# A change to a kernel

A Trainium2 kernel in raw Bass. Each change is traced through the code before it is run; then its result is given, and at the end why.

## The inputs

From the reference program:

~~~python
D_MODEL = 1024
BATCH = 1
SEQ = 256
DEPTH = 1
DEC_BATCH = 8
DEC_SEQ = 1
PAST_LEN = 1024
PAGE_SIZE = 128
HEAD_DIM = 64
A_HEADS = 8
A_WIDTH = A_HEADS * HEAD_DIM
A_DECAY_RANK = 64
A_ICLR_RANK = 64
A_GATE_RANK = 128
A_GN_EPS = 64e-5
B_HEADS = 8
B_KV_HEADS = 2
B_GROUP = B_HEADS // B_KV_HEADS
B_WIDTH = B_HEADS * HEAD_DIM
KV_WIDTH = B_KV_HEADS * HEAD_DIM
CMP_BLOCK = 32
CMP_HIDDEN = 128
SEL_BLOCK = 64
SEL_RATIO = SEL_BLOCK // CMP_BLOCK
TOP_N = 16
WINDOW = 512
Q_BLOCK = 128
FORCE_SCORE = 1e4
N_BUCKETS = 32
MAX_EXACT = N_BUCKETS // 2
MAX_DISTANCE = 1024
N_EXPERTS = 32
TOP_K = 4
D_FF = 1024
SWIGLU_ALPHA = 1.702
SWIGLU_LIMIT = 7.0
MOE_CHUNK = 128
NORM_EPS = 1e-6
NEG_INF = -1e30
A_COLS = (A_WIDTH, A_WIDTH, A_WIDTH, A_DECAY_RANK, A_ICLR_RANK, A_GATE_RANK)
A_PROJ = 3 * A_WIDTH + A_DECAY_RANK + A_ICLR_RANK + A_GATE_RANK
B_PROJ = B_WIDTH + 6 * KV_WIDTH + 3 * B_HEADS
GATE_PROJ = 2 * D_MODEL
MIX_COLS = (A_PROJ, B_PROJ, GATE_PROJ)
~~~

The reference program's inputs, by name, type and shape:

~~~text
x_prompt: float32 [1, 256, 1024]
x_sample: float32 [8, 1, 1024]
cache_cmp_kv: float32 [1, 80, 128, 2, 2, 64]
cache_sel_kv: float32 [1, 80, 128, 2, 2, 64]
state_win_kv: float32 [1, 8, 512, 2, 2, 64]
state_rwkv: float32 [1, 8, 8, 64, 64]
state_rwkv_shift: float32 [1, 8, 1792]
page_table: int32 [8, 8]
norm_attn: float32 [1, 1024]
w_in: float32 [1, 1024, 5144]
mu_shift: float32 [1, 1792]
w0: float32 [1, 512]
w_decay_up: float32 [1, 64, 512]
a0: float32 [1, 512]
w_iclr_up: float32 [1, 64, 512]
w_gate_up: float32 [1, 128, 512]
k_k: float32 [1, 512]
k_a: float32 [1, 512]
r_k: float32 [1, 8, 64]
ln_x_w: float32 [1, 512]
ln_x_b: float32 [1, 512]
pe_cmp_k: float32 [1, 32, 64]
pe_cmp_v: float32 [1, 32, 64]
w_cmp_k1: float32 [1, 2048, 128]
w_cmp_k2: float32 [1, 128, 64]
w_cmp_v1: float32 [1, 2048, 128]
w_cmp_v2: float32 [1, 128, 64]
rel_bias: float32 [32, 8]
w_br_a: float32 [1, 512, 1024]
w_br_b: float32 [1, 512, 1024]
w_out: float32 [1, 1024, 1024]
norm_ffn: float32 [1, 1024]
w_router: float32 [1, 1024, 32]
b_router: float32 [1, 32]
w_up: float32 [1, 32, 1024, 2048]
b_up: float32 [1, 32, 2048]
w_down: float32 [1, 32, 1024, 1024]
b_down: float32 [1, 32, 1024]
norm_final: float32 [1024]
~~~

## The kernel

This version passes the check below. Parts that the changes do not touch are left out, as marked.

~~~python
import math
from contextlib import ExitStack
import numpy as np
import concourse.bass as bass
from concourse import mybir
F32 = mybir.dt.float32
BF16 = mybir.dt.bfloat16
I32 = mybir.dt.int32
U32 = mybir.dt.uint32
ALU = mybir.AluOpType
ACT = mybir.ActivationFunctionType
AX = mybir.AxisListType.X
P = 128
D = 1024
KD = D // P
TP, TS = 256, 8
T = TP + TS
TILES = [(0, P), (P, P), (TP, TS)]
# ... lines 19 to 24 left out
NORM_EPS, GN_EPS = 1e-6, 64e-5
NPAGE, PAGE, NB = 8, 128, 8
PAST = NPAGE * PAGE
NEG = -1e30
SCALE = HD ** -0.5
NEXP, TOPK, FF = 32, 4, 1024
# ... lines 31 to 33 left out
SLOTS = 64
MORE = 16
# ... lines 36 to 42 left out
NPRM = _r
# ... lines 44 to 78 left out
def build(nc, a, o, scratch):
    ctx = ExitStack()
    with ctx:
        stage_sems = []
        def sem(name, lasting=False):
            s = nc.alloc_semaphore(name)
            if not lasting:
                stage_sems.append(s)
            return s
# ... lines 88 to 91 left out
        def sb(stack, name, shape, dt=F32, side=None):
            return stack.enter_context(nc.sbuf_tensor(name, shape, dt, side=side))
        def at(name, shape, place, dt=F32):
            return nc.alloc_sbuf_tensor_at(name, shape, dt, offset=place)
        class Signal:
            def __init__(self, name, lasting=False):
                self.sem, self.n = sem(name, lasting), 0
        def stepper(eng, chain):
            def step(ins, signal=None):
                s = signal or chain
                s.n += 1
                ins.then_inc(s.sem, 1)
                eng.wait_ge(s.sem, s.n)
            return step
        act_chain, dve_chain, pool_chain = (Signal(n + "_step", lasting=True) for n in ("act", "dve", "pool"))
        psum = ctx.enter_context(nc.psum_tensor("bank", [P, 8, 512], F32))
# ... lines 108 to 112 left out
        gain = sb(ctx, "ffn_gain", [P, D])
        R = {}
        after = P
# ... lines 116 to 140 left out
        def slot_of(k):
            return pairs[k // 2][:, k % 2, :]
# ... lines 143 to 176 left out
        def cmp_weights(sp, dst, late, done, paced=False):
# ... lines 178 to 218 left out
        def project(ps, ar, q, wc, av, br, vt, ktt, r, k, v):
            with nc.Block() as block, ExitStack() as st:
                hT = C["hT"]
                w = sb(st, "w_group", [P, 3, KD, 256])
                rows = sb(st, "prm_rows", [NPRM, P])
                ss = sb(st, "square_sums", [P, 3])
# ... lines 225 to 245 left out
                sq, ms, root, xn_ok = sem("squares"), sem("mean_squares"), sem("roots"), sem("xn_ready")
# ... lines 247 to 300 left out
                def _(act):
# ... lines 302 to 309 left out
                    def squares(i, t):
                        n = TILES[t][1]
                        sq_tmp = flat(br)[:, 0:D] if i % 2 == 0 else flat(br)[:, D:2 * D]
                        act.wait_ge(x_in[t], 16)
                        if i == 2:
                            act.wait_ge(sq, 1)
                        nc.scalar.activation(sq_tmp[0:n], x[0:n, t, :], ACT.Square, accum_out=ss[0:n, t:t + 1]).then_inc(sq, 1)
                    def rooted(i, t):
                        n = TILES[t][1]
                        act.wait_ge(ms, i + 1)
                        nc.scalar.activation(ss[0:n, t:t + 1], ss[0:n, t:t + 1], ACT.Sqrt).then_inc(root, 1)
# ... lines 321 to 376 left out
                def _(dve):
# ... lines 378 to 380 left out
                    def mean(i, t):
                        n = TILES[t][1]
                        dve.wait_ge(sq, i + 1)
                        ts_(ss[0:n, t:t + 1], ss[0:n, t:t + 1], 1.0 / D, NORM_EPS, ALU.mult, ALU.add).then_inc(ms, 1)
                    def scaled(i, t):
                        n = TILES[t][1]
                        dve.wait_ge(root, i + 1)
                        step(nc.vector.reciprocal(ss[0:n, t:t + 1], ss[0:n, t:t + 1]))
                        ts_(x[0:n, t, :], x[0:n, t, :], ss[0:n, t:t + 1], None, ALU.mult).then_inc(xn_ok, 1)
# ... lines 390 to 470 left out
                def _(pe):
# ... lines 472 to 533 left out
                    for i in range(6):
                        t0, n = TILES[i // 2]
# ... lines 536 to 566 left out
        def rwkv_chunks(ar, q, bk, wc, av, br, vt, ktt, r, v):
            with nc.Block() as block, ExitStack() as st:
                L, X, Y, AK, RK = (sb(st, "m_" + n, [P, 16, HD]) for n in ("L", "X", "Y", "AK", "RK"))
# ... lines 570 to 576 left out
                n, half = TS * 8, HD // 2
                sS, vec, val, s_in, wkv_out = (C[z] for z in ("sS", "vec", "val", "s_in", "wkv_out"))
                m_c, m_a, m_b = sem("at_bt_done"), sem("bt_rows_done"), sem("kt_rows_done")
                l_ok, y_ok, x_ok, rb_ok, ak_ok, rk_ok = (Signal("m_%s_ready" % z) for z in ("L", "Y", "X", "RB", "AK", "RK"))
# ... lines 581 to 584 left out
                nd, ne, sd, s_ok = sem("add_done"), sem("add_ready"), sem("step_done"), Signal("state_ready")
# ... lines 586 to 592 left out
                def _(sp):
                    heads = lambda t: t.rearrange("b (h d) -> (b h) d", h=8)
                    rows = lambda t, i: t.rearrange("b h i j -> (b h) (i j)")[:, half * HD * i:half * HD * (i + 1)]
# ... lines 596 to 646 left out
                def _(dve):
# ... lines 648 to 650 left out
                    pair = lambda b, j: psum[:, b:b + 2, :].rearrange("p a (m c f) -> p (a m) c f", m=4, c=2)[:, :, j, :]
# ... lines 652 to 706 left out
                def _(pe):
# ... lines 708 to 775 left out
                    def added(lo, lh, rh, start, ok):
# ... lines 777 to 801 left out
                    for c in range(1, 4):
# ... lines 803 to 807 left out
                        for m in range(4):
                            for gs in halves_of:
                                lo = HD * (4 * (c % 2) + m)
# ... lines 811 to 814 left out
                        for m in range(4):
                            for gs in halves_of:
                                lo = HD * (4 * (c % 2) + m)
# ... lines 818 to 829 left out
        def attend():
            with ExitStack() as st:
                sel = sb(st, "sel_rows", [P, NB, 2, 4, 256])
                rows = sb(st, "sel_row_ids", [P, 16], U32)
# ... lines 834 to 849 left out
        def compress(sel, rows, qg, yb, B0, B1, gtok, bin_):
            with nc.Block() as block, ExitStack() as st:
# ... lines 852 to 861 left out
                n_h, half = TS * 8, HD // 2
# ... lines 863 to 865 left out
                eps = sb(st, "gn_eps", [P, 1])
                sqr, aff, eps_ok = (sem("gn_" + z) for z in ("squares", "affine", "eps"))
# ... lines 868 to 896 left out
                    b = scratch["bias"].tensor
# ... lines 898 to 926 left out
                def _(act):
# ... lines 928 to 956 left out
                    for kv in range(2):
                        for g in range(2):
                            nc.scalar.activation(gl[:, kv, g, :], banks[4 + 2 * kv + g][:, 0:T], ACT.Gelu_apprx_tanh,
                                                 bias=peb[:, kv:kv + 1]).then_inc(gl_ok, 1)
# ... lines 961 to 1109 left out
        def attend_prompt(sel, rows, qg, yb, B0, B1, gtok, sc_, sel_in, bin_):
            with nc.Block() as block, ExitStack() as st:
# ... lines 1112 to 1130 left out
                def _(sp):
# ... lines 1132 to 1136 left out
                    sp.dma_start(sc_["bias"], bass.AP(scratch["bias"].tensor, ZERO, [[0, 16], [NX, 8], [1, PAST + 1]])).then_inc(sc_["in"], 16)
                    sp.wait_ge(cin, 16)
                @block.gpsimd
                def _(pool):
# ... lines 1141 to 1150 left out
                    for s in range(NB):
                        pool.wait_ge(mtd, s + 1)
                        for c in range(2):
                            pool.indirect_dma_start(sel[:, s, c].rearrange("p r n -> p (r n)"), None, src,
                                                    bass.IndirectOffsetOnAxis(ap=rows[:, 2 * s + c:2 * s + c + 1], axis=0)).then_inc(sel_in[s], 16)
                @block.scalar
                def _(act):
                    def gate(t):
                        act.wait_ge(mtd, t + 1)
                        nc.scalar.activation(gT[:, t, :], gate_bank(t)[:, 0:T], ACT.Tanh, scale=0.5).then_inc(mte, 1)
# ... lines 1161 to 1165 left out
                    for i, (h, tt) in enumerate(units):
                        nk = P * (tt + 1)
                        act.wait_ge(se_, i + 1)
                        for br in range(2):
                            ins = nc.scalar.activation(s_sb[:, i % 2, br, 0:nk], s_sb[:, i % 2, br, 0:nk], ACT.Exp,
                                                       bias=mx[:, i, br:br + 1], accum_out=den[:, i, br:br + 1])
# ... lines 1172 to 1177 left out
                        nc.scalar.activation(pTs[:, i % 2, 0:2 * nk], banks[2 + i % 2][:, 0:2 * nk], ACT.Copy).then_inc(te, 1)
                    gate(tile_beside[15])
                @block.vector
                def _(dve):
# ... lines 1182 to 1207 left out
                    def scores(i):
                        h, tt = units[i]
                        nk = P * (tt + 1)
                        bias = (B0, B1)[tt][:, h, ::-1][:, None, :].to_broadcast([P, 2, nk])
# ... lines 1212 to 1242 left out
                def _(pe):
# ... lines 1244 to 1314 left out
                    for i in range(16):
                        lo, n = (0, KD) if i < 8 else (KD // 2 * (i % 2), KD // 2)
# ... lines 1317 to 1323 left out
        def attend_samples(sel, qg, yb, B1, sc_, sel_in, br_in):
            with nc.Block() as block, ExitStack() as st:
                Q, bias, const, c_in = (sc_[z] for z in ("Q", "bias", "const", "in"))
# ... lines 1327 to 1336 left out
                ss, sw, PTc = b1[:, 0:PAST + 1], b1[:, PAST + 1:PAST + 514], b1[:, PAST + 514:PAST + 514 + P]
# ... lines 1338 to 1351 left out
                sexp, ptd, pte_a, pte_d, pv, y_ok, yt, ybt, ybe = (
                    sem("s_" + n) for n in ("exp", "p_turned", "pT_act", "pT_dve", "pv", "y_ready", "y_turned", "yb_turned", "yb_ready"))
# ... lines 1354 to 1372 left out
                def _(act):
# ... lines 1374 to 1377 left out
                    for u in by_act:
# ... lines 1379 to 1382 left out
                        if u == 5:
                            act.wait_ge(cx, 1)
                            nc.scalar.activation(sc[:], sc[:], ACT.Exp, bias=mx[:, 0:1], accum_out=den[:, 0:1]).then_inc(cexp, 1)
                    act.wait_ge(sx, 1)
                    nc.scalar.activation(ss, ss, ACT.Exp, bias=mx[:, 1:2], accum_out=den[:, 1:2]).then_inc(sexp, 1)
                    act.wait_ge(sx, 2)
                    nc.scalar.activation(sw, sw, ACT.Exp, bias=mx[:, 2:3], accum_out=den[:, 2:3]).then_inc(sexp, 1)
# ... lines 1390 to 1396 left out
                def _(dve):
# ... lines 1398 to 1466 left out
                    nc.vector.reduce_sum(y[:], parts.rearrange("p a d -> p d a"), axis=AX).then_inc(y_ok, 1)
                @block.tensor
                def _(pe):
# ... lines 1470 to 1473 left out
                    mmul(banks[0][:, 2 * P:2 * P + 24], one_b, sc_["gtok"][0:TS, 2, :], start=True, stop=True).then_inc(own_d, 1)
# ... lines 1475 to 1555 left out
                    pe.wait_ge(y_ok, 1)
# ... lines 1557 to 1559 left out
        def merge(sel, br_in):
            with nc.Block() as block, ExitStack() as st:
# ... lines 1562 to 1606 left out
                def _(act):
                    nc.scalar.activation(root_w[:], ident[:, 0:1], ACT.Sqrt)
                    for m in range(KD):
                        act.wait_ge(od, m + 1)
                        nc.scalar.activation(xT[:, m, :], banks[m % 2][:, 0:T], ACT.Copy, scale=0.5).then_inc(oe, 1)
                    act.wait_ge(partd, 1)
                    nc.scalar.activation(part[:, 0, :], banks[2][:, 0:T], ACT.Copy).then_inc(part_a, 1)
# ... lines 1614 to 1674 left out
        B, S = {}, {}
# ... lines 1676 to 1693 left out
        def route(st):
# ... lines 1695 to 1698 left out
            ss, top_d = sb(st, "ffn_ss", [P, 3]), sb(st, "top_below", [P, 3, TOPK])
# ... lines 1700 to 1720 left out
            ms, root, h_ok, td, te, lgd, rkd = (sem("rt_" + n) for n in (
                "ms", "root", "h_ready", "turned", "x_ready", "logits", "ranks"))
            more_ok, more_tab, more_rows = (sem("rt_more_" + n) for n in ("cells", "table", "rows"))
            own_ok, first_d, first_ok = (sem("rt_first_" + n) for n in ("pick", "summed", "rows"))
# ... lines 1725 to 1729 left out
            def act_routes(act):
                act.wait_ge(ms, 2)
                nc.scalar.activation(ss[:], ss[:], ACT.Sqrt).then_inc(root, 1)
                nc.scalar.activation(warm[:], ident[:, 0:1], ACT.Exp)
                def rows_out(i):
                    t, n, cols = i // 2, TILES[i // 2][1], slice(512 * (i % 2), 512 * (i % 2) + 512)
                    act.wait_ge(td, i + 1)
                    nc.scalar.activation(x[0:n, t, cols], row_banks[i][0:n, :], ACT.Copy).then_inc(te, 1)
                    if i == 0:
                        act.wait_ge(rst_ok, 1)
                    nc.scalar.activation(h[0:n, t, cols], row_banks[i][0:n, :], ACT.Copy, scale=ss[0:n, t:t + 1]).then_inc(h_ok, 1)
                    if i % 2:
                        t0 = TILES[t][0]
                        act.wait_ge(h_ok, i + 1)
                        act.dma_start(scratch["h"][t0:t0 + n, :], h[0:n, t, :]).then_inc(S["rows_stored"], 16)
# ... lines 1745 to 1751 left out
                nc.scalar.activation(B["x0"], banks[4], ACT.Copy).then_inc(first_ok, 1)
            def dve_routes(dve):
# ... lines 1754 to 1761 left out
                ts_(ss[:, 0:2], means(0, 2, P), NORM_EPS, None, ALU.add).then_inc(ms, 1)
                ts_(ss[0:TS, 2:3], means(2, 3, TS), NORM_EPS, None, ALU.add).then_inc(ms, 1)
                dve.wait_ge(root, 1)
                nc.vector.reciprocal(ss[:], ss[:]).then_inc(rst_ok, 1)
# ... lines 1766 to 1800 left out
                dve.wait_ge(S["x_turned"], 1)
# ... lines 1802 to 1856 left out
            def pool_routes_more(pool):
                pool.wait_ge(more_rows, 1)
            def pe_routes_more(pe):
# ... lines 1860 to 1866 left out
            def pe_routes(pe):
# ... lines 1868 to 1874 left out
                for i in range(6):
                    t0, n = TILES[i // 2]
# ... lines 1877 to 1907 left out
                mm.then_inc(S["x_turned"], 1)
# ... lines 1909 to 1917 left out
        def expert_tiles(B, S, st, sp_routes, pool_routes, act_routes, dve_routes, pe_routes, gains, dve_routes_more, pool_routes_more, pe_routes_more):
            early_banks = ((2, 7), (2, 4), (0, 2), (0, 3), (1, 5), (1, 6))
            late_banks = ((2, 4), (2, 2), (0, 3), (0, 5), (1, 0), (1, 1))
            LATE = 16
            linear_ok = sem("ex_linear_ready")
            root_in = sb(st, "root_table", [P, 1])
            names = ("w", "x_in", "x_turned", "xT", "up", "g", "lin", "sig", "l", "h", "h_turned", "hT", "down", "y_ready", "comb", "idx", "pick", "tw", "back", "added")
            w_in, x_in, x_turned, xT_ready, up_done, g_ready, lin_ready, sig_ready, l_ok, h_ready, h_turned, hT_ready, \
# ... lines 1926 to 1944 stand in the diff
                    sp_routes(sp)
                    def up(e, wait, parts=range(4), first_free=False):
                        for q in parts:
                            if first_free and q == 0:
                                sp.wait_ge(S["up_used"], 1)
                            elif wait and q < 3:
                                sp.wait_ge(S["up_used"], 3 * (e - 1) + q + 1)
                            elif wait:
                                sp.wait_ge(S["up_done"], e)
                            sp.dma_start(pairs[q][:],
                                         a["w_up"][0][bass.ds(e, 1), 256 * q:256 * q + 256, :].rearrange("e (p c) n -> (e p) c n", c=2)
                                         ).then_inc(ring_in[2 * q], 16)
                    def down(e, half, wait):
                        for j in range(2):
                            slot = 8 + 4 * half + 2 * j
                            if wait and j < 1:
                                sp.wait_ge(S["down_used"], 1 * (e - 2) + j + 1)
                            elif wait:
                                sp.wait_ge(S["down_done"], e - 1)
                            sp.dma_start(pairs[slot // 2][:],
                                         a["w_down"][0][bass.ds(e, 1), 512 * j:512 * j + 512, :].rearrange("e (p b c) n -> (e p) b (c n)", b=2, c=2)
                                         ).then_inc(ring_in[slot], 16)
                    up(1, True, (1, 2, 3))
                    up(2, True, first_free=True)
# ... lines 1969 to 1978 stand in the diff
                        for k in range(8):
# ... lines 1980 to 1989 stand in the diff
                    sp.wait_ge(win_copied, 16)
                    sp.wait_ge(outs.sem, outs.n)
                @block.gpsimd
                def _(pool):
                    step = stepper(pool, pool_chain)
                    last_row = pool.to_reg(2 * T - 1)
                    def gather(e, n, wait):
                        if wait:
                            pool.wait_ge(S["x_in"], 16 * (e - 1))
                        nc.gpsimd.tensor_copy(B["si"][:], src_row[:, bass.ds(e, 1)]).then_inc(S["idx"], 1)
                        pool.wait_ge(S["idx"], n)
                        if wait:
                            pool.wait_ge(S["x_turned"], e)
                        pool.nop(nofuse=True)
                        pool.indirect_dma_start(B["xg"][:], None, halves(scratch["h"]), bass.IndirectOffsetOnAxis(ap=B["si"][:, 0:1], axis=0),
                                                bounds_check=last_row, oob_is_err=False).then_inc(S["x_in"], 16)
                    pool_routes(pool)
# ... lines 2007 to 2013 stand in the diff
                        pool.wait_ge(idx, c + 1)
                        if not first:
                            pool.wait_ge(x_turned, c)
                        pool.nop(nofuse=True)
# ... lines 2018 to 2025 stand in the diff
                    def turned_h(e):
                        act.wait_ge(S["h_turned"], e + 1)
                        nc.scalar.activation(B["hT"][:].rearrange("p a b -> p (a b)"), banks[7][:], ACT.Copy).then_inc(S["hT_ready"], 1)
                    def sigmoid(e):
                        act.wait_ge(S["g_ready"], e + 1)
                        nc.scalar.activation(B["sig"][:], B["g"][:], ACT.Sigmoid, scale=1.702).then_inc(S["sig_ready"], 1)
                    def rows(e, wait):
                        act.wait_ge(S["down_done"], e + 1)
                        if wait:
                            act.wait_ge(S["comb"], 3 * e)
                        nc.scalar.activation(B["y"][:], banks[4][:], ACT.Copy).then_inc(S["y_ready"], 1)
                    sigmoid(0)
                    turned_h(0)
                    sigmoid(1)
                    rows(0, False)
                    with act.Fori(2, LATE) as e:
                        turned_h(e - 1)
                        sigmoid(e)
# ... lines 2044 to 2056 stand in the diff
                        nc.scalar.activation(B["sig"][:], B["g"][:], ACT.Sigmoid, scale=1.702).then_inc(sig_ready, 1)
                        act.wait_ge(h_turned, c + 1)
                        copy(B["hT"][:].rearrange("p a b -> p (a b)"), banks[7]).then_inc(hT_ready, 1)
# ... lines 2060 to 2079 stand in the diff
                    dve_routes(dve)
                    def gained_x(e):
                        dve.wait_ge(S["x_turned"], e + 1)
                        gains(banks[6])
                    def back(e):
                        nc.vector.tensor_copy(B["tw"][:], slot_tw[:, bass.ds(e, 1), :].rearrange("p c j -> p (c j)")).then_inc(S["tw_read"], 1)
                        dve.wait_ge(S["tw_read"], e + 1)
                        nc.vector.tensor_scalar(B["back"][:], B["iota"][:], B["tw"][:, 0:1], B["tw"][:, 1:2], ALU.is_equal, ALU.mult).then_inc(S["back_ready"], 1)
                    def adds(e, wait, to):
                        if wait:
                            dve.wait_ge(S["added"], 6 * e)
                        for i, (t, bank) in enumerate(to):
                            n = TILES[t][1]
                            dve.wait_ge(S["comb"], 3 * e + i // 2 + 1)
                            dst = x[0:n, t, 512 * (i % 2):512 * (i % 2) + 512]
                            nc.vector.tensor_tensor(dst, banks[bank][0:n, :], dst, ALU.add).then_inc(S["added"], 1)
                    def pick_upper(e):
                        nc.vector.tensor_copy(B["pick_up"][:], B["pick"][:, bass.ds(e, 1)].to_broadcast([2 * NEXP, SLOTS])).then_inc(S["pick_up"], 1)
# ... lines 2098 to 2104 stand in the diff
                        dve.wait_ge(S["g_ready"], e + 1)
                        dve.wait_ge(S["u_read"], e + 1)
                        nc.vector.scalar_tensor_tensor(lin[:], lin[:], 1.0, g[:], ALU.add, ALU.mult).then_inc(linear_ok, 1)
# ... lines 2108 to 2114 stand in the diff
                    gained_x(1)
                    tile(1)
                    gained_x(2)
                    pick_lower(1)
                    adds(0, False, early_banks)
                    back(1)
# ... lines 2121 to 2147 stand in the diff
                        nc.vector.tensor_copy(B["pick_up"][:], B["pick"][:, bass.ds(e, 1)].to_broadcast([2 * NEXP, SLOTS])).then_inc(pick_ok, 1)
                        dve.wait_ge(x_turned, c + 1)
                        for k in range(2):
# ... lines 2151 to 2165 left out
                        nc.vector.tensor_scalar(B["back"][:], B["iota"][:], B["tw"][:, 0:1], B["tw"][:, 1:2], ALU.is_equal, ALU.mult).then_inc(back_ok, 1)
                        dve.wait_ge(comb_ok, c + 1)
                        for i, (t, bank) in enumerate(sums):
                            n = TILES[t][1]
                            dst = x[0:n, t, 512 * (i % 2):512 * (i % 2) + 512]
# ... lines 2171 to 2197 stand in the diff
                    def turn_x(e, back=False):
                        pe.wait_ge(S["x_in"], 16 * e)
                        if back:
                            pe.wait_ge(S["added"], 6 * (e - 2))
                        for k in range(4):
                            mm = nc.tensor.transpose(banks[6][:, P * k:P * k + P], B["xg"][:, 256 * (k // 2):256 * (k // 2) + 256].rearrange("s (p c) -> s c p", c=2)[:, k % 2, :], ident)
                        mm.then_inc(S["x_turned"], 1)
                    def turn_h(e):
                        pe.wait_ge(S["h_ready"], e + 1)
                        for k in range(4):
                            mm = nc.tensor.transpose(banks[7][:, P * k:P * k + P], B["h"][:].rearrange("s (p c) -> s c p", c=4)[:, k, :], ident)
                        mm.then_inc(S["h_turned"], 1)
                    def comb(e, wait, to, read=None):
                        pe.wait_ge(S["y_ready"], e + 1)
                        pe.wait_ge(S["back_ready"], e + 1)
                        if wait:
                            pe.wait_ge(S["added"], 6 * e)
                        for i, (t, bank) in enumerate(to):
                            if bank == 0:
                                pe.wait_ge(S["u_read"], read)
                            hs = slice(SLOTS * (i % 2), SLOTS * (i % 2) + SLOTS)
                            mm = mmul(banks[bank], B["back"][hs, P * t:P * t + P], B["y"][hs, :], start=True, stop=True)
                            if i % 2:
                                mm.then_inc(S["comb"], 1)
                    def up(e, wait, back, late=False, first_pair=None, e_ninth=False):
                        if late:
                            pe.wait_ge(S["added"], 6 * (e - 1))
# ... lines 2225 to 2227 left out
                        for n in (0, 2, 1, 3):
                            lo, es = SLOTS * (n % 2), slice(NEXP * (n // 2), NEXP * (n // 2) + NEXP)
                            mmul(banks[n // 2][lo:lo + SLOTS, :], B["pick_up"][es, :], B["bias"][es, 512 * n:512 * n + 512], start=True, stop=False)
                        pe.wait_ge(S["xT_ready"], e + 1)
                        for k in range(KD):
                            if back and k == 2:
                                comb(e - 2, back > 1, early_banks)
                            if back and k == 4:
                                pe.wait_ge(S["added"], 6 * (e - 2) + 1)
                            if wait and not late and k == 4:
                                turn_h(e - 1)
                            if first_pair is not None and k == 0:
# ... lines 2240 to 2244 left out
                            for n in range(4):
                                lo = SLOTS * (n % 2)
                                mm = mmul(banks[n // 2][lo:lo + SLOTS, :], B["xT"][:, k % 4, SLOTS * (k // 4):SLOTS * (k // 4) + SLOTS],
                                          (ninth[:, k, :] if e_ninth and k < 2 else slot_of(k))[:, 512 * n:512 * n + 512], start=False, stop=(k == KD - 1))
                            if k % 2 and k < KD - 1:
# ... lines 2250 to 2256 stand in the diff
                            pe.wait_ge(S["added"], 6 * (e - 1) + 1)
                        pe.wait_ge(S["pick_down"], e + 1)
# ... lines 2259 to 2264 stand in the diff
                                k = 4 * j + c
                                for n in range(2):
                                    mm = mmul(banks[4][SLOTS * n:SLOTS * n + SLOTS, :], B["hT"][:, k % 4, SLOTS * (k // 4):SLOTS * (k // 4) + SLOTS],
                                              slot_of(8 + 4 * half + 2 * j + c // 2)[:, D * (c % 2) + 512 * n:D * (c % 2) + 512 * n + 512], start=False, stop=(k == KD - 1))
                            if j < 1:
                                mm.then_inc(S["down_used"], 1)
                        mm.then_inc(S["down_done"], 1)
                    pe_routes(pe)
                    up(0, False, 0, False, ring_in[0])
                    turn_x(1)
                    up(1, True, 0, False, S["ninth_in"], True)
                    turn_x(2)
                    down(0, 0, 0, False)
                    up(2, True, 1)
                    turn_x(3, True)
                    down(1, 0, 1, True)
# ... lines 2281 to 2309 stand in the diff
                        pe.wait_ge(x_in, 16 * (c + 1))
                        for k in range(4):
                            mm = nc.tensor.transpose(banks[6][:, P * k:P * k + P], B["xg"][:, P * k:P * k + P], ident)
                        mm.then_inc(x_turned, 1)
# ... lines 2314 to 2316 left out
                        for n in range(4):
                            lo = SLOTS * (n % 2)
                            for k in range(KD):
                                mmul(banks[n // 2][lo:lo + SLOTS, :], B["xT"][:, k % 4, SLOTS * (k // 4):SLOTS * (k // 4) + SLOTS],
                                     slot_of(k)[:, 512 * n:512 * n + 512], start=(k == 0), stop=False)
                            mm = mmul(banks[n // 2][lo:lo + SLOTS, :], B["pick_up"][0:NEXP, :], B["bias"][0:NEXP, 512 * n:512 * n + 512], start=False, stop=True)
# ... lines 2323 to 2327 left out
                        pe.wait_ge(hT_ready, c + 1)
                        for n in range(2):
                            lo = SLOTS * n
                            for k in range(KD):
                                mmul(banks[4][lo:lo + SLOTS, :], B["hT"][:, k % 4, SLOTS * (k // 4):SLOTS * (k // 4) + SLOTS],
                                     slot_of(8 + k // 2)[:, D * (k % 2) + 512 * n:D * (k % 2) + 512 * n + 512], start=(k == 0), stop=False)
                            mm = mmul(banks[4][lo:lo + SLOTS, :], B["pick_up"][0:NEXP, :], B["bias"][0:NEXP, 2 * FF + 512 * n:2 * FF + 512 * n + 512], start=False, stop=True)
                        mm.then_inc(down_done, 1)
                        pe.wait_ge(y_ready, c + 1)
                        pe.wait_ge(back_ok, c + 1)
                        for i, (t, bank) in enumerate(sums):
# ... lines 2339 to 2346 stand in the diff
        clear_semaphores()
        expert_buffers()
        experts()
        bridge.close()
CONST_NAMES = ("c_masks", "c_carry", "c_hot", "c_cmp_seen", "c_cols", "c_samples", "c_numbers", "c_rank", "c_dest", "c_pick")
SCRATCH = [("rwkv_in", (6, TS, 512), F32), ("rwkv_out", (TS, 512), F32),
           ("bias", (8, NX), F32), ("h", (T, D), F32)]
# ... lines 2354 to 2357 left out
OUTS = [('y_p', (1, TP, D)), ('y_s', (TS, 1, D)), ('cmp_p', (1, 1, TP, 2, 2, HD)), ('sel_p', (1, 1, TP, 2, 2, HD)),
        ('win_p', (1, 1, TP, 2, 2, HD)), ('wkv_p', (1, 1, 8, HD, HD)), ('shift_p', (1, 1, AP_COLS)),
        ('cmp_s', (1, TS, 1, 2, 2, HD)), ('sel_s', (1, TS, 1, 2, 2, HD)), ('win_s', (1, TS, 512, 2, 2, HD)),
# ... lines 2361 to 2377 left out
~~~

## The check

Each version is built for the chip and then run in the instruction-level simulator with its race detector on. The run must end, and the outputs must be finite and agree with the reference within bounds. A version can fail by a data race, a semaphore race, a deadlock, NaN or inf, wrong values, a read of memory that it has not written, or a refusal by the build. The simulator fills memory that was never written with NaN and refuses most reads of bytes that still belong to an earlier tile.

## Change 1, to the kernel above

~~~diff
--- before.py
+++ after.py
@@ -1926,19 +1926,21 @@
                 down_done, y_ready, comb_ok, idx, pick_ok, tw_read, back_ok, added = (sem("more_" + n) for n in names)
             y = B["y"]
             sums = ((0, 2), (0, 3), (1, 5), (1, 6), (2, 7), (2, 0))
-            sq_out, z = ([slot_of(3 * i + t)[:, 0:D] for t in range(3)] for i in range(2))
-            ss = sb(st, "final_ss", [P, 3])
-            sq, ms, root, y_ok = (sem("fin_" + n) for n in ("squares", "ms", "root", "y_ready"))
-            x_ok = Signal("fin_x_ready")
+            sq_out, z = [slot_of(t)[:, 0:D] for t in range(3)], slot_of(3)[0:TS, 0:D]
+            ss, eps = sb(st, "final_ss", [P, 3]), sb(st, "final_eps", [P, 1])
+            sq, root, z_ok, s_ok, eps_ok = (sem("fin_" + n) for n in ("squares", "roots", "sample_gained", "sample_scale", "eps"))
+            y_ok = [sem(f"fin_y_ready{t}") for t in range(3)]
             def more_of(eng):
                 return eng.value_load(over[0:1, 0:1], min_val=0, max_val=MORE)
-            def each(eng, tile, count=None, routes_more=None):
+            def each(eng, tile, count=None, routes_more=None, done=None):
                 with eng.If((more_of(eng) if count is None else count) > 0):
                     if routes_more is not None:
                         routes_more(eng)
                     tile(0, eng.value_load(over[0:1, MORE:MORE + 1], min_val=0, max_val=NEXP - 1), True)
                     with eng.Fori(1, MORE) as c:
                         tile(c, eng.value_load(over[0:1, bass.ds(c + MORE, 1)], min_val=0, max_val=NEXP - 1), False)
+                    if done is not None:
+                        done(eng)
             with nc.Block() as block:
                 @block.sync
                 def _(sp):
@@ -1969,10 +1971,11 @@
                     down(2, 0, True)
                     up(3, True)
                     down(3, 1, True)
-                    with sp.Fori(2, NEXP // 2) as pair:
-                        for half in range(2):
-                            up(2 * pair + half, True)
-                            down(2 * pair + half, half, True)
+                    def pairs_of_experts(lo, hi):
+                        with sp.Fori(lo, hi) as pair:
+                            for half in range(2):
+                                up(2 * pair + half, True)
+                                down(2 * pair + half, half, True)
                     def further(c, e, first):
                         if not first:
                             sp.wait_ge(down_done, c)
@@ -1980,10 +1983,16 @@
                             sp.dma_start(slot_of(k), a["w_up"][0][bass.ds(e, 1), P * k:P * k + P, :].rearrange("e p n -> (e p) n")).then_inc(w_in, 16)
                             sp.dma_start(slot_of(8 + k // 2)[:, D * (k % 2):D * (k % 2) + D],
                                          a["w_down"][0][bass.ds(e, 1), P * k:P * k + P, :].rearrange("e p n -> (e p) n")).then_inc(w_in, 16)
-                    sp.wait_ge(S["down_done"], NEXP)
-                    each(sp, further)
-                    for t, (t0, n) in enumerate(TILES):
-                        sp.wait_ge(y_ok, t + 1)
+                    def ring_empty(sp):
+                        sp.wait_ge(S["down_done"], LATE)
+                    def ring_empty_again(sp):
+                        sp.wait_ge(down_done, MORE)
+                    pairs_of_experts(2, LATE // 2)
+                    each(sp, further, None, ring_empty, ring_empty_again)
+                    pairs_of_experts(LATE // 2, NEXP // 2)
+                    for t in (0, 2, 1):
+                        t0, n = TILES[t]
+                        sp.wait_ge(y_ok[t], 1)
                         dst = o["y_p"][0, t0:t0 + n, :] if t < 2 else o["y_s"][:, 0, :]
                         sp.dma_start(dst, x[0:n, t, :]).then_inc(outs.sem, 16)
                         outs.n += 16
@@ -2007,7 +2016,7 @@
                     step(nc.gpsimd.memset(B["xg"][:], 0.0))
                     pool.wait_ge(S["table_read"], 1)
                     gather(1, 1, False)
-                    with pool.Fori(1, NEXP - 1) as e:
+                    with pool.Fori(1, LATE - 1) as e:
                         gather(e + 1, e + 1, True)
                     def further(c, e, first):
                         nc.gpsimd.tensor_copy(B["si"][:], src_row[:, bass.ds(c + NEXP, 1)]).then_inc(idx, 1)
@@ -2018,8 +2027,15 @@
                         pool.indirect_dma_start(B["xg"][:], None, halves(scratch["h"]), bass.IndirectOffsetOnAxis(ap=B["si"][:, 0:1], axis=0),
                                                 bounds_check=last_row, oob_is_err=False).then_inc(x_in, 16)
                         pool.wait_ge(x_in, 16 * (c + 1))
-                    pool.wait_ge(S["x_turned"], NEXP)
-                    each(pool, further, None, pool_routes_more)
+                    def rows_taken(pool):
+                        pool.wait_ge(x_turned, MORE)
+                    pool.wait_ge(S["x_turned"], LATE)
+                    each(pool, further, None, pool_routes_more, rows_taken)
+                    with pool.Fori(LATE - 1, NEXP - 1) as e:
+                        gather(e + 1, e + 1, True)
+                    (_, n2) = TILES[2]
+                    pool.wait_ge(S["added"], 6 * (NEXP - 1) + 2)
+                    nc.gpsimd.tensor_tensor(z, x[0:n2, 2, :], gain[0:n2, :], ALU.mult).then_inc(z_ok, 1)
                 @block.scalar
                 def _(act):
                     act_routes(act)
@@ -2044,13 +2060,6 @@
                         rows(e - 1, True)
                     turned_h(LATE - 1)
                     rows(LATE - 1, True)
-                    with act.Fori(LATE, NEXP - 1) as e:
-                        sigmoid(e)
-                        turned_h(e)
-                        rows(e, True)
-                    sigmoid(NEXP - 1)
-                    turned_h(NEXP - 1)
-                    rows(NEXP - 1, True)
                     copy = lambda dst, bank: nc.scalar.activation(dst, bank[:], ACT.Copy)
                     def further(c, e, first):
                         act.wait_ge(g_ready, c + 1)
@@ -2060,20 +2069,24 @@
                         act.wait_ge(down_done, c + 1)
                         copy(y[:], banks[4]).then_inc(y_ready, 1)
                     each(act, further)
+                    with act.Fori(LATE, NEXP - 1) as e:
+                        sigmoid(e)
+                        turned_h(e)
+                        rows(e, True)
+                    sigmoid(NEXP - 1)
+                    turned_h(NEXP - 1)
                     nc.scalar.activation(root_in[:], ident[:, 0:1], ACT.Sqrt)
-                    act.wait_ge(x_ok.sem, 1)
-                    def squares(t, n):
+                    rows(NEXP - 1, True)
+                    act.wait_ge(eps_ok, 2)
+                    for i, t in enumerate((2, 0, 1)):
+                        n = TILES[t][1]
+                        act.wait_ge(S["added"], 6 * (NEXP - 1) + 2 * i + 2)
                         nc.scalar.activation(sq_out[t][0:n], x[0:n, t, :], ACT.Square, accum_out=ss[0:n, t:t + 1]).then_inc(sq, 1)
-                    def rooted(t, n):
-                        act.wait_ge(ms, t + 1)
-                        nc.scalar.activation(ss[0:n, t:t + 1], ss[0:n, t:t + 1], ACT.Sqrt).then_inc(root, 1)
-                    (_, n0), (_, n1), (_, n2) = TILES
-                    squares(0, n0)
-                    squares(1, n1)
-                    rooted(0, n0)
-                    squares(2, n2)
-                    rooted(1, n1)
-                    rooted(2, n2)
+                        act.wait_ge(sq, i + 1)
+                        nc.scalar.activation(ss[0:n, t:t + 1], ss[0:n, t:t + 1], ACT.Sqrt, bias=eps[0:n, 0:1], scale=1.0 / D).then_inc(root, 1)
+                    act.wait_ge(z_ok, 1)
+                    act.wait_ge(s_ok, 1)
+                    nc.scalar.activation(x[0:TS, 2, :], z, ACT.Copy, scale=ss[0:TS, 2:3]).then_inc(y_ok[2], 1)
                 @block.vector
                 def _(dve):
                     g, lin, h = B["g"], B["lin"], B["h"]
@@ -2098,7 +2111,7 @@
                     def pick_lower(e):
                         dve.wait_ge(S["down_done"], e)
                         nc.vector.tensor_copy(B["pick_down"][:], B["pick"][:, bass.ds(e, 1)].to_broadcast([2 * NEXP, SLOTS])).then_inc(S["pick_down"], 1)
-                    def tile(e):
+                    def tile(e, picked=True):
                         dve.wait_ge(S["up_done"], e + 1)
                         nc.vector.tensor_scalar(g[:], banks[0][:], 7.0, None, ALU.min).then_inc(S["g_ready"], 1)
                         nc.vector.tensor_scalar(lin[:], banks[1][:], 7.0, -7.0, ALU.min, ALU.max).then_inc(S["u_read"], 1)
@@ -2108,7 +2121,8 @@
                         dve.wait_ge(linear_ok, e + 1)
                         dve.wait_ge(S["sig_ready"], e + 1)
                         nc.vector.tensor_tensor(h[:], lin[:], B["sig"][:], ALU.mult).then_inc(S["h_ready"], 1)
-                        pick_upper(e + 1)
+                        if picked:
+                            pick_upper(e + 1)
                     back(0)
                     dve.wait_ge(S["rows_stored"], 48)
                     tile(0)
@@ -2121,27 +2135,21 @@
                     tile(2)
                     gained_x(3)
                     pick_lower(2)
-                    with dve.Fori(3, LATE) as e:
+                    with dve.Fori(3, LATE - 1) as e:
                         adds(e - 2, True, early_banks)
                         back(e - 1)
                         tile(e)
                         gained_x(e + 1)
                         pick_lower(e)
+                    adds(LATE - 3, True, early_banks)
+                    back(LATE - 2)
+                    tile(LATE - 1, False)
+                    pick_lower(LATE - 1)
                     adds(LATE - 2, True, late_banks)
                     back(LATE - 1)
-                    with dve.Fori(LATE, NEXP - 1) as e:
-                        pick_lower(e)
-                        tile(e)
-                        gained_x(e + 1)
-                        adds(e - 1, True, late_banks)
-                        back(e)
-                    pick_lower(NEXP - 1)
-                    tile(NEXP - 1)
-                    adds(NEXP - 2, True, late_banks)
-                    back(NEXP - 1)
                     more_tiles = more_of(dve)
-                    adds(NEXP - 1, True, late_banks)
-                    dve.wait_ge(S["added"], 6 * NEXP)
+                    adds(LATE - 1, True, late_banks)
+                    dve.wait_ge(S["added"], 6 * LATE)
                     def further(c, e, first):
                         if not first:
                             dve.wait_ge(down_done, c)
@@ -2171,27 +2179,35 @@
                             nc.vector.tensor_tensor(dst, banks[bank][0:n, :], dst, ALU.add).then_inc(added, 1)
                         dve.wait_ge(added, 6 * (c + 1))
                     each(dve, further, more_tiles, dve_routes_more)
+                    pick_upper(LATE)
+                    gained_x(LATE)
+                    pick_lower(LATE)
+                    tile(LATE)
+                    gained_x(LATE + 1)
+                    back(LATE)
+                    with dve.Fori(LATE + 1, NEXP - 1) as e:
+                        pick_lower(e)
+                        tile(e)
+                        gained_x(e + 1)
+                        adds(e - 1, True, late_banks)
+                        back(e)
+                    nc.vector.memset(ss[:], 0.0).then_inc(eps_ok, 1)
+                    nc.vector.memset(eps[:], NORM_EPS).then_inc(eps_ok, 1)
+                    pick_lower(NEXP - 1)
+                    tile(NEXP - 1, False)
+                    adds(NEXP - 2, True, late_banks)
+                    back(NEXP - 1)
+                    adds(NEXP - 1, True, late_banks)
                     step = stepper(dve, dve_chain)
-                    step(nc.vector.memset(ss[:], 0.0), x_ok)
-                    def gained(t, n):
-                        step(nc.vector.tensor_tensor(z[t][0:n], x[0:n, t, :], gain[0:n, :], ALU.mult))
-                    def mean(t, n):
-                        dve.wait_ge(sq, t + 1)
-                        nc.vector.tensor_scalar(ss[0:n, t:t + 1], ss[0:n, t:t + 1], 1.0 / D, NORM_EPS, ALU.mult, ALU.add).then_inc(ms, 1)
-                    def scaled(t, n):
-                        dve.wait_ge(root, t + 1)
-                        step(nc.vector.reciprocal(ss[0:n, t:t + 1], ss[0:n, t:t + 1]))
-                        nc.vector.tensor_scalar(x[0:n, t, :], z[t][0:n], ss[0:n, t:t + 1], None, ALU.mult).then_inc(y_ok, 1)
-                    (_, n0), (_, n1), (_, n2) = TILES
-                    gained(0, n0)
-                    mean(0, n0)
-                    gained(1, n1)
-                    mean(1, n1)
-                    scaled(0, n0)
-                    gained(2, n2)
-                    mean(2, n2)
-                    scaled(1, n1)
-                    scaled(2, n2)
+                    for i, t in enumerate((2, 0, 1)):
+                        n = TILES[t][1]
+                        dve.wait_ge(root, i + 1)
+                        if t == 2:
+                            nc.vector.reciprocal(ss[0:n, t:t + 1], ss[0:n, t:t + 1]).then_inc(s_ok, 1)
+                        else:
+                            step(nc.vector.reciprocal(ss[0:n, t:t + 1], ss[0:n, t:t + 1]))
+                            dve.wait_ge(S["added"], 6 * NEXP)
+                            nc.vector.scalar_tensor_tensor(x[0:n, t, :], x[0:n, t, :], ss[0:n, t:t + 1], gain[0:n, :], ALU.mult, ALU.mult).then_inc(y_ok[t], 1)
                 @block.tensor
                 def _(pe):
                     mmul = nc.tensor.matmul
@@ -2250,7 +2266,6 @@
                                 mm.then_inc(S["up_used"], 1)
                         mm.then_inc(S["up_done"], 1)
                     def down(e, pair, half, wait, late=False):
-                        pe.wait_ge(S["hT_ready"], e + 1)
                         if wait:
                             pe.wait_ge(S["y_ready"], e)
                         if late:
@@ -2259,6 +2274,7 @@
                         for n in range(2):
                             mmul(banks[4][SLOTS * n:SLOTS * n + SLOTS, :], B["pick_down"][0:NEXP, :], B["bias"][0:NEXP, 2 * FF + 512 * n:2 * FF + 512 * n + 512],
                                  start=True, stop=False)
+                        pe.wait_ge(S["hT_ready"], e + 1)
                         for j in range(2):
                             pe.wait_ge(ring_in[8 + 4 * half + 2 * j], 16 * (pair + 1))
                             for c in range(4):
@@ -2281,29 +2297,22 @@
                     up(3, True, 2)
                     turn_x(4, True)
                     down(2, 1, 0, True)
-                    with pe.Fori(2, LATE // 2) as pair:
+                    with pe.Fori(2, LATE // 2 - 1) as pair:
                         up(2 * pair, True, 2)
                         turn_x(2 * pair + 1, True)
                         down(2 * pair - 1, pair - 1, 1, True)
                         up(2 * pair + 1, True, 2)
                         turn_x(2 * pair + 2, True)
                         down(2 * pair, pair, 0, True)
+                    up(LATE - 2, True, 2)
+                    turn_x(LATE - 1, True)
+                    down(LATE - 3, LATE // 2 - 2, 1, True)
+                    up(LATE - 1, True, 2)
+                    down(LATE - 2, LATE // 2 - 1, 0, True)
                     comb(LATE - 2, True, late_banks, LATE)
                     turn_h(LATE - 1)
                     down(LATE - 1, LATE // 2 - 1, 1, True, True)
-                    def expert(e, pair, half, more):
-                        up(e, True, 0, True)
-                        comb(e - 1, True, late_banks, e + 1)
-                        if more:
-                            turn_x(e + 1)
-                        turn_h(e)
-                        down(e, pair, half, True, True)
-                    with pe.Fori(LATE // 2, NEXP // 2 - 1) as pair:
-                        for half in range(2):
-                            expert(2 * pair + half, pair, half, True)
-                    expert(NEXP - 2, NEXP // 2 - 1, 0, True)
-                    expert(NEXP - 1, NEXP // 2 - 1, 1, False)
-                    comb(NEXP - 1, True, late_banks, NEXP)
+                    comb(LATE - 1, True, late_banks, LATE)
                     def further(c, e, first):
                         if not first:
                             pe.wait_ge(added, 6 * c)
@@ -2339,8 +2348,27 @@
                             hs = slice(SLOTS * (i % 2), SLOTS * (i % 2) + SLOTS)
                             mm = mmul(banks[bank], B["back"][hs, P * t:P * t + P], y[hs, :], start=True, stop=True)
                         mm.then_inc(comb_ok, 1)
-                    pe.wait_ge(S["added"], 6 * NEXP)
-                    each(pe, further, None, pe_routes_more)
+                    def sums_taken(pe):
+                        pe.wait_ge(added, 6 * MORE)
+                    pe.wait_ge(S["added"], 6 * LATE)
+                    each(pe, further, None, pe_routes_more, sums_taken)
+                    def expert(e, pair, half, more, behind=True):
+                        up(e, True, 0, True)
+                        if behind:
+                            comb(e - 1, True, late_banks, e + 1)
+                        if more:
+                            turn_x(e + 1)
+                        turn_h(e)
+                        down(e, pair, half, True, True)
+                    turn_x(LATE)
+                    expert(LATE, LATE // 2, 0, True, False)
+                    expert(LATE + 1, LATE // 2, 1, True)
+                    with pe.Fori(LATE // 2 + 1, NEXP // 2 - 1) as pair:
+                        for half in range(2):
+                            expert(2 * pair + half, pair, half, True)
+                    expert(NEXP - 2, NEXP // 2 - 1, 0, True)
+                    expert(NEXP - 1, NEXP // 2 - 1, 1, False)
+                    comb(NEXP - 1, True, late_banks, NEXP)
         rwkv()
         clear_semaphores()
         attend()
~~~

### Trace

**1. The hunks in order.**
- Setup: one `sq_out` (slots 0–2), `z` on slot 3, new `eps`, `root`, `z_ok`, `s_ok`, `eps_ok`, three `y_ok`; `each` gains `done`.
- SP: the pair loop is split at `LATE // 2` = 8, further tiles sit between, outputs go in order 0, 2, 1.
- Pool: gathers are split at 15/16, `rows_taken` is new, and `z` is computed on Pool.
- ACT: the further tiles move before expert 16; the tail becomes Square, then Sqrt with bias and scale.
- DVE: the loop stops at expert 14, 15 is unrolled with `tile(LATE - 1, False)`, further tiles follow, then 16–31 and a new tail.
- PE `down`: the `hT_ready` wait moves behind the bias matmuls.
- PE main: the early loop stops before pair 7, which is unrolled without `turn_x(16)`; `comb(15)`, further tiles, `turn_x(16)` and experts 16–31 follow.

**2. SP ring.** `pairs_of_experts(2, 8)` loads experts 4–15. `ring_empty` waits for `S["down_done"]` 16, so all sixteen downs have read the slots. The further tiles run c = 0..15 and `ring_empty_again` waits for `down_done` 16 = `MORE`. Expert 16 then waits for `up_used` 3·15 + q + 1 = 46..48, which experts 0–15 supply (3 each, 48). With no further tile, the ordinary ring waits apply. The ring counts close.

**3. Pool.** The first loop ends at gather(15); `S["x_turned"]` 16 comes from `turn_x(15)` (one from the routes, plus 1..15). Inside the If, each further DMA is waited for. `rows_taken` waits for 16 further turns, so gather(16) cannot overwrite `xg` during a transpose. gather(16) needs `x_in` 240 (15·16) and `idx` 16 (15 + 1). Both are reachable.

**4. DVE counts.** `gained_x` runs 4..15 in the loop, then 16, 17, then 18..31: each once. `pick_upper(16)` is skipped in `tile(15, False)` and made after the further tiles, so their overwrite of `pick_up` does not survive into expert 16. `pick_lower` runs 15, 16, 17..30, 31. `back(16)` needs `tw_read` 17, and sixteen earlier copies plus its own give that. The bodies of `dve_routes_more` and `pe_routes_more` are left out, so what else they overwrite is not judged.

**5. `down` with the moved wait.** The bias matmuls write bank 4 with `start=True` and read `pick_down` and `bias`, not `hT`. `hT_ready` still stands before the first `B["hT"]` read. Bank 4 must have been read by `rows(e-1)`, which `pe.wait_ge(S["y_ready"], e)` covers. Bank 4 has another reader: `early_banks` has `(2, 4)` at index 1, so `adds` reads `banks[4][0:8, :]`. Which line makes `down` wait for that?

**6. Passing order, a middle trip.** For pair 6: `up(12)` issues `comb(10)` at k = 2, into banks 7, 4, 2, 3, 5, 6. `turn_x(13, True)` waits for `added` 6·11 = 66, all of `adds(10)`. Then `down(11)` writes bank 4. So the `back` wait in `turn_x` is what frees bank 4. The first such trip is alike: `up(2)` with `comb(0)`, `turn_x(3, True)` waiting for 6, `down(1)`.

**7. The unrolled pair 7.** `up(14, True, 2)` issues `comb(12)`; `turn_x(15, True)` waits for 78, all of `adds(12)`; `down(13)` is safe. Next comes `up(15, True, 2)`: `comb(13)` at k = 2 writes bank 4, and at k = 4 the wait is `6 * (e - 2) + 1` = 79, only the first add of `adds(13)`, which reads bank 7. The bank 4 add is increment 80. The removed `turn_x(16, True)` held the wait for 84. `down(14, 7, 0, True)` now follows directly.

**8. Does another wait supply increment 80?**
- `S["y_ready"]` 14 is `rows(13)`, before `comb(13)`.
- `if late:` is not taken, because `late` is False here.
- `S["pick_down"]` 15 comes from `pick_lower(14)`, in DVE trip e = 14, while `adds(13)` follows that loop.
- `turn_h(14)` inside `up(15)` waits for `h_ready` 15, from `tile(14)`, also earlier than `adds(13)`.
- The ring waits come from SP DMAs, whose waits are on `up_used`, `up_done`, `down_used` and `down_done`, all incremented by PE.
- The left-out lines 2225–2227 run before `comb(13)` is issued, so they cannot wait for its adds. Lines 2240–2244 hang on the `first_pair` test and are not seen; the printed `turn_x` wait of the old order is the one that covered these adds.
- `hT_ready` 15 stands after the bias matmuls and needs only `tile(14)` and the transpose.

Nothing printed orders the DVE read of bank 4 (partitions 0–7, columns 0–511) before the PE bias matmul onto partitions 0–63 of bank 4.

**9. Is the overlap real?** The Trainium skill's PSUM page forbids two engines on one bank and quadrant at once, and calls for a semaphore guard by bank × quadrant. Here both bank and bytes match in quadrant 0. In time, six k steps of matmuls separate `comb(13)` from `down(14)`, so the DVE read probably finishes first and the values may be right. Elapsed time is not an ordering for the race detector.

**10. Later PE places.** `comb(14)` waits for `added` 84, too late for `down(14)`. `down(15)` is late and waits for 85, the bank 4 add of `late_banks`. `comb(15)` asks `u_read` 16, given by `tile(15)`, and `y_ready` 16, given by `rows(15)`. `up(16)` follows the wait for 96. `expert(16)` skips its comb and `expert(17)` combs 16, matching DVE's `adds(16)` in trip 17. No cycle appears.

**11. Tail.** The adds finish tile 2 at 188, tile 0 at 190, tile 1 at 192, matching the ACT waits 6·31 + 2i + 2. Slots 0–3 are free by then, since `comb(31)` follows every expert matmul. `eps` and `ss` are set before `eps_ok` 2. Pool reads `x` and `gain` in SBUF, which is legal. ACT overwrites `x` tile 2 only after `z_ok`. DVE overwrites tiles 0 and 1 after `root`, which follows the Square. Each reciprocal is waited for.

**12. Weighing.** The counts and the tail close on printed lines. The dropped `turn_x(16, True)` took the only printed wait for `adds(13)` before `down(14)` rewrites bank 4. The path is unconditional, so the forecast is a data race on PSUM bank 4, with values likely still right in simulated time.

Verdict before the run: it fails with a data race (chance of passing: 12 in 100).

### Result

The version failed with a data race.

~~~text
PsumBankConflict: PSUM bank conflict (core 0): PE WRITE(bank) and the earlier DVE READ(bank) both use PSUM bank 4, partitions 0-31, and nothing orders them: the earlier instruction is DVE instruction #756 and engine PE is only synchronized with DVE instructions through #755.
Prior Instruction I-5911 : DVE TensorTensor wait:S[ex_comb]>=40 out=[dt.float32@x_set+2560:[[3072, 8], [1, 512]]] in=[dt.float32@bank_set+2048:[[4096, 8], [1, 512]], dt.float32@x_set+2560:[[3072, 8], [1, 512]]] op=AluOpType.add  update:S[ex_added]++1
Current Instruction I-6993 :  PE Matmult wait:S[ex_pick_down]>=15 out=[dt.float32@bank_set+2048:[[4096, 64], [1, 512]]] in=[dt.float32@ex_bias_58_set+2048:[[3072, 32], [1, 512]], dt.float32@ex_pick_down_4902_set:[[64, 32], [1, 64]]] start_tensor_calc=True stop_tensor_calc=False tile_size=(32, 64) tile_position=(0, 0) 
~~~

## Trying a fix

Steps 7 and 8 found this. The PE write is the first bias matmul of `down(14)`, waiting for `ex_pick_down` 15. The DVE read waits for `ex_comb` 40 = 3·13 + 1, so it is `adds(13)`'s bank 4 add. The removed `turn_x(16, True)` held the `added` wait for 84.

~~~diff
--- before.py
+++ after.py
@@ -2309,4 +2309,5 @@
                     down(LATE - 3, LATE // 2 - 2, 1, True)
                     up(LATE - 1, True, 2)
+                    pe.wait_ge(S["added"], 6 * (LATE - 2))
                     down(LATE - 2, LATE // 2 - 1, 0, True)
                     comb(LATE - 2, True, late_banks, LATE)
~~~

The wait for 84 puts every add of `adds(13)` before the bank 4 write. DVE can supply it: `adds(13)` needs only `comb(13)`, issued inside `up(15)` ahead of the wait, and no increment from `down(14)`. The next adds need `comb(14)`, issued later, so no uncounted increment races and no cycle appears. The remaining risk is a fault that the early stop hid, in the further tiles' left-out lines or the new tail. Chance of passing: 84 in 100.

The patched version passed the check.

The run confirms that the one added wait clears the conflict and that the regrouped experts and new tail pass with it; the patched version was not run on a chip. It cures the fault and keeps the whole change. Count 80 would cover bank 4, so 84 gives up overlap with the last four adds of `adds(13)`. The forecast's "needs only `comb(13)`" is too narrow: `adds(13)` also waits for `added` 78, which `turn_x(15, True)` has already waited for.

## Why change 1 failed

The deciding rule is the check's: two engines that use one PSUM bank on the same partitions need an ordering between them. The Trainium skill's PSUM page likewise asks for a semaphore guard by bank and quadrant. Before the change, the `added` wait inside the last early trip's `turn_x` protected these lines.

No line protects the pair on a chip, and a collision there would be a hardware error with wrong data. Yet once PE has passed the wait for 79 it still has 16 matmuls of `up(15)` (k = 4 to 7) to run, so the overlap is likely avoided by timing. Not run on a chip.

The trace in hindsight. Steps 5 to 8 decided it, and they hold. Step 5 asked what frees bank 4, step 6 found the wait inside `turn_x`, step 7 found it dropped, and step 8 ruled out the other printed waits.

The recount gives 6·13 + 1 = 79, 6·14 = 84, 16·15 = 240, 3·15 + 1 = 46 and 6·31 + 2 = 188.

Step 1 lists `root` among the new names, which is wrong: the code before the change already had a semaphore `root`. Nothing in the verdict rests on it. Step 8 left lines 2240–2244 unseen; the result settles that they bring no ordering here. Step 4 left the bodies of `dve_routes_more` and `pe_routes_more` unjudged. The patched version keeps them, so they raise no failure in the check. Step 9's remark that the values may be right is a guess; no run shows it.

To carry over. When the last trip of a pipelined loop is unrolled and a call is dropped from it, list the semaphore waits inside that call and check, for each PSUM bank or buffer rewritten next, that another wait still covers its last read, not only the first of its group.
